# A change to a kernel

A Trainium2 kernel in raw Bass. Each change is traced through the code before it is run; then its result is given, and at the end why.

## The inputs

From the reference program:

~~~python
D_MODEL = 2048
BATCH = 1
SEQ = 256
DEPTH = 1
RMS_EPS = 1e-6
ATTN_HEADS = 16
ATTN_HEAD_DIM = 128
Q_LORA = 512
KV_LORA = 256
IDX_HEADS = 16
IDX_DIM = 64
INDEX_TOPK = 256
Q_BLOCK = 128
SSM_EXPAND = 2
SSM_INNER = SSM_EXPAND * D_MODEL
SSM_HEAD_DIM = 64
SSM_HEADS = SSM_INNER // SSM_HEAD_DIM
SSM_GROUPS = 8
SSM_HEADS_PER_GROUP = SSM_HEADS // SSM_GROUPS
SSM_STATE = 128
SSM_CONV = 4
SSM_CONV_DIM = SSM_INNER + 2 * SSM_GROUPS * SSM_STATE
SSM_CHUNK = 256
PEER_HEADS = 8
PEER_NKEYS = 128
PEER_EXPERTS = PEER_NKEYS * PEER_NKEYS
PEER_KEY_DIM = 128
PEER_TOPK = 16
PEER_BLOCK = 128
IN_WIDTHS = (Q_LORA, KV_LORA, IDX_DIM, IDX_HEADS, SSM_INNER, SSM_CONV_DIM, SSM_HEADS, D_MODEL, D_MODEL)
IN_WIDTH = sum(IN_WIDTHS)
IN_OFFSETS = tuple(int(o) for o in np.cumsum(IN_WIDTHS)[:-1])
kernel_name = "hybrid_dsa_mamba2_peer_block"
_drawn_inputs = setup_inputs
def setup_inputs(seed: int = 0) -> dict:
    key = jax.random.key(seed)
    ks = jax.random.split(key, 26)
    L = DEPTH
    f32 = jnp.float32
    def nrm(k, shape, fan_in):
        return jax.random.normal(k, shape, f32) * (fan_in ** -0.5)
    def gain(k, n):
        return 1.0 + 0.02 * jax.random.normal(k, (L, n), f32)
    dt0 = jnp.exp(jax.random.uniform(ks[13], (L, SSM_HEADS), f32, minval=float(np.log(1e-3)), maxval=float(np.log(1e-1))))
    return {
        "x": jax.random.normal(ks[0], (BATCH, SEQ, D_MODEL), f32),
        "g_norm1": gain(ks[1], D_MODEL),
        "w_in": nrm(ks[2], (L, D_MODEL, IN_WIDTH), D_MODEL),
        "g_cq": gain(ks[3], Q_LORA),
        "g_ckv": gain(ks[4], KV_LORA),
        "w_uq": nrm(ks[5], (L, Q_LORA, ATTN_HEADS * ATTN_HEAD_DIM), Q_LORA),
        "w_ukv": nrm(ks[6], (L, KV_LORA, ATTN_HEADS * 2 * ATTN_HEAD_DIM), KV_LORA),
        "g_qn": gain(ks[7], ATTN_HEAD_DIM),
        "g_kn": gain(ks[8], ATTN_HEAD_DIM),
        "w_iq": nrm(ks[9], (L, Q_LORA, IDX_HEADS * IDX_DIM), Q_LORA),
        "w_o_attn": nrm(ks[10], (L, ATTN_HEADS * ATTN_HEAD_DIM, D_MODEL), ATTN_HEADS * ATTN_HEAD_DIM),
        "conv_w": nrm(ks[11], (L, SSM_CONV, SSM_CONV_DIM), SSM_CONV),
        "conv_b": 0.02 * jax.random.normal(ks[12], (L, SSM_CONV_DIM), f32),
        "dt_bias": dt0 + jnp.log(-jnp.expm1(-dt0)),
        "a_log": jnp.log(jax.random.uniform(ks[14], (L, SSM_HEADS), f32, minval=1.0, maxval=16.0)),
        "d_skip": 1.0 + 0.1 * jax.random.normal(ks[15], (L, SSM_HEADS), f32),
        "g_ssm": gain(ks[16], SSM_INNER),
        "w_o_ssm": nrm(ks[17], (L, SSM_INNER, D_MODEL), SSM_INNER),
        "w_out": nrm(ks[18], (L, D_MODEL, D_MODEL), D_MODEL),
        "g_norm2": gain(ks[19], D_MODEL),
        "w_peer_q": nrm(ks[20], (L, D_MODEL, PEER_HEADS * 2 * PEER_KEY_DIM), D_MODEL),
        "peer_keys": nrm(ks[21], (L, PEER_HEADS, 2, PEER_NKEYS, PEER_KEY_DIM), PEER_KEY_DIM),
        "peer_u": nrm(ks[22], (L, PEER_EXPERTS, D_MODEL), D_MODEL),
        "peer_v": nrm(ks[23], (L, PEER_EXPERTS, D_MODEL), PEER_HEADS),
    }
def setup_inputs(seed=0):
    import zlib
    import numpy as np
    out = dict(_drawn_inputs(seed))
    spreads = {}
    factors = {'g_cq': 3.142,
     'g_ckv': 5.605,
     'g_qn': 6.281,
     'g_kn': 7.519,
     'g_ssm': 16.726,
     'conv_b': 3.958,
     'g_norm2': 7.468}
    for name, (base, spread) in spreads.items():
        noise = np.random.default_rng([zlib.crc32(name.encode()), seed]).standard_normal(out[name].shape)
        drawn = base * np.exp(spread * noise) if base else spread * noise
        out[name] = __import__('jax').numpy.asarray(drawn.astype(out[name].dtype))
    for name, factor in factors.items():
        out[name] = (out[name] * factor).astype(out[name].dtype)
    return out
~~~

## The kernel

This version passes the check below. Parts that the changes do not touch are left out, as marked.

~~~python
from contextlib import ExitStack
import concourse.bass as bass
from concourse import mybir
ALU = mybir.AluOpType
ACT = mybir.ActivationFunctionType
AX = mybir.AxisListType
# ... lines 7 to 12 stand in the diff
PIECE_KC = 2
RING = 4
AHEAD = RING - 1
# ... lines 16 to 21 stand in the diff
EPS = 1e-6
RSQRT_MAGIC = float(0x5F3759DF)
class Steps:
    def __init__(self, eng, sem):
        self.eng, self.sem, self.n, self.offset = eng, sem, 0, 0
    def mark(self, instruction):
        instruction.then_inc(self.sem, 1)
        self.n += 1
        return self.n
    def wait(self, n=None):
        self.eng.wait_ge(self.sem, self.offset + (self.n if n is None else n))
    def wait_apart(self, passed):
        self.wait()
        self.eng.sem_inc(passed, 1)
    def enter(self, index, per_trip, first=0):
        self.n -= first * per_trip
        self.start, self.per = self.n, per_trip
        self.offset, self.first = index * per_trip, first
# ... lines 40 to 42 left out
def hybrid_block(nc, x, g_norm1, w_in, g_cq, g_ckv, w_uq, w_ukv, g_qn, g_kn, w_iq, w_o_attn,
                 conv_w, conv_b, dt_bias, a_log, d_skip, g_ssm, w_o_ssm, w_out,
                 g_norm2, w_peer_q, peer_keys, peer_u, peer_v, out):
    T, D = x.shape[1], x.shape[2]
    NT = T // P
    KC = D // P
# ... lines 49 to 54 left out
    SH = dt_bias.shape[1]
    INNER = g_ssm.shape[1]
    SG = 8
    GH = SH // SG
    SHD = INNER // SH
# ... lines 60 to 63 left out
    PH = peer_keys.shape[1]
    NK = peer_keys.shape[3]
    PK = 16
# ... lines 67 to 76 left out
    KP = KC // PIECE_KC
# ... lines 78 to 88 left out
    G_P = 4 * KP
    n_wout = n_ssm + SG * G_P
    n_pq = n_wout + 4 * KP
    n_all = n_pq + 4 * KP
# ... lines 93 to 96 left out
    top = [(nc.sbuf_base + 63) // 64 * 64]
    most = [0]
    def sb(name, shape, dtype=F32):
        size = 4
        for s in shape[1:]:
            size *= s
        t = nc.alloc_sbuf_tensor_at(name, shape, dtype, offset=top[0])
        top[0] += (size + 31) // 32 * 32
        most[0] = max(most[0], top[0])
        return t
# ... lines 107 to 125 left out
    r_act = top[0]
    act_hi = sb("act_hi", [P, KC, T], F32R)
    act_lo = sb("act_lo", [P, KC, T], F32R)
# ... lines 129 to 134 stand in the diff
    r_after_bc = top[0]
    attn_hi = sb("attn_hi", [P, HEADS, T], F32R)
    attn_lo = sb("attn_lo", [P, HEADS, T], F32R)
    r_after_attn = top[0]
# ... lines 139 to 160 left out
    top[0] = r_qi
# ... lines 162 to 164 left out
    top[0] = r_attn_end
# ... lines 166 to 168 left out
    top[0] = r_after_bc
    x_sb = sb("x_sb", [P, NT, D])
    x_junk = sb("x_junk", [P, D])
    rows = sb("rows", [P, 3, P])
    cqn = sb("cqn", [P, NT, QL])
    assert top[0] <= r_after_attn
    top[0] = r_attn_end
    ckvn = sb("ckvn", [P, NT, KVL])
    kidx2 = sb("kidx2", [P, NT, 2, IDXD])
    sp = sb("sp", [P, 8, NT * SH])
    x_junk2 = sb("x_junk2", [P, D])
    qi_lo = sb("qi_lo", [P, IDXH * IDXD // P, T], F32R)
    top[0] = r_after_bc
# ... lines 182 to 184 left out
    r_after_y = top[0]
# ... lines 186 to 202 left out
    UNITS = NT * PH
    top[0] = r_after_y
    x1 = sb("x1", [P, NT, D])
    r_keys = top[0]
    keys = sb("keys", [P, 2 * PH, P])
    top[0] = r_keys
    h2 = sb("h2", [P, NT, D])
    keys_t = sb("keys_t", [P, 2 * PH, NK])
    r_late = top[0]
    top[0] = r_bc
# ... lines 213 to 216 left out
    top[0] = r_after_bc
# ... lines 218 to 229 left out
    g_max = sb("g_max", [P, UNITS])
    g_sum = sb("g_sum", [P, UNITS])
    g_inv = sb("g_inv", [P, UNITS])
    eid = sb("eid", [P, UNITS, PK], U32)
    gate = sb("gate", [P, UNITS, PK])
    dots = sb("dots", [P, 2, PK])
# ... lines 236 to 243 stand in the diff
    top[0] = r_ident_end
    cand = sb("cand", [P, 2, PK, PK])
    pick = sb("pick", [P, 2, PK, PK])
    assert top[0] <= r_consts
    top[0] = r_act
# ... lines 249 to 254 stand in the diff
    with ExitStack() as ctx:
        def sem(name):
            return ctx.enter_context(nc.semaphore(name))
        acc = [ctx.enter_context(nc.psum_tensor(f"acc{i}", [P, 2, BANK], F32)) for i in "AB"]
        A, B = acc
        small = ctx.enter_context(nc.psum_tensor("small", [P, 2, BANK], F32))
        pair_d = ctx.enter_context(nc.psum_tensor("pair_d", [P, 2, BANK], F32))
        raw_landed = [sem(f"raw_landed{i}") for i in range(RING)]
        hi_split = sem("hi_split")
        lo_split = sem("lo_split")
        w_used = sem("w_used")
        acc_free_act = sem("acc_free_act")
        acc_free_dve = sem("acc_free_dve")
        small_full = sem("small_full")
        small_free_act = sem("small_free_act")
# ... lines 270 to 278 left out
        pool_passed = sem("pool_passed")
# ... lines 280 to 322 left out
        h2_ready = sem("h2_ready")
        unit_ids = sem("unit_ids")
        top_ready = sem("top_ready")
        gate_exp = sem("gate_exp")
        u_landed = [sem(f"u_landed{i}") for i in range(U_RING)]
        v_landed = [sem(f"v_landed{i}") for i in range(V_RING)]
        u_free = sem("u_free")
# ... lines 330 to 332 left out
        gelued = sem("gelued")
        weighed = sem("weighed")
        scaled = sem("scaled")
# ... lines 336 to 341 stand in the diff
        U_idx = U_first + 4
        U_cum = U_idx + IDXH
        U_attn = U_cum + 1
# ... lines 345 to 348 left out
        G_U, G_ACT, G_DVE = 4, 2, 2
        sf_act_g, sf_dve_g = sf_act_j + J * J_ACT, sf_dve_j + J * J_DVE
        U_late = U_ssm + SG * G_U
        sf_act_l, sf_dve_l = sf_act_g + SG * G_ACT, sf_dve_g + SG * G_DVE
# ... lines 353 to 358 left out
        af_dve_l, af_act_l = af_dve_g + 5 * SG, af_act_g + 2 * SG
# ... lines 360 to 368 left out
        def top_units(u):
            return range(2 * u, 2 * u + 2) if u < 8 else range(0)
# ... lines 371 to 377 left out
        def v_freed(r):
            return v_groups(r if r < V_IN_U else r + U_RING)
        def v_slot(n):
            if V_IN_U <= n < V_IN_U + U_RING:
                return u_slots[:, n - V_IN_U, :]
            return v_slots[:, v_ring(n) % V_RING, :]
        def v_landing(n):
# ... lines 385 to 390 stand in the diff
                    + sum(m % RING == k % RING and m <= k for m in gates))
        class At:
            def __init__(self, k, index=0, per=0):
# ... lines 394 to 396 left out
            def count(self, add=0):
# ... lines 398 to 411 left out
        def done(eng, at):
            eng.wait_ge(w_used, at.count(1))
        block = ctx.enter_context(nc.Block())
        @block.sync
        def _(sp):
            for t in range(NT):
                sp.dma_start(x_sb[:, t, :], x[0, t * P:(t + 1) * P, :]).then_inc(x_landed[t], 16)
            def piece(n, local, w, row0, col0, width=BANK):
                slot = local % RING
                if not (isinstance(n, int) and n < RING):
                    sp.wait_ge(lo_split, n - RING + 1)
                src = w[0, bass.ds(row0, PIECE_KC * P), bass.ds(col0, width)]
                sp.dma_start(w_raw[:, slot, :, 0:width],
                             src.rearrange("(k p) n -> p k n", p=P)).then_inc(raw_landed[slot], 16)
            def full_block(n, local, w, col0, width=BANK):
                for j in range(KP):
                    piece(n + j, local + j, w, j * PIECE_KC * P, col0, width)
            def gate_block(n, local, g):
                for j in range(KP):
                    slot = (local + j) % RING
# ... lines 432 to 439 left out
            for j in range(KP):
# ... lines 441 to 443 left out
                sp.dma_start(w_raw[:, n % RING, :, IN2 - SH:IN2],
                             src.rearrange("(k p) n -> p k n", p=P)).then_inc(raw_landed[n % RING], 16)
            for i, v in enumerate((dt_bias, a_log, d_skip)):
                sp.dma_start(steps_bc[:, i, :], v[0:1, :].broadcast_to([P, SH])).then_inc(steps_landed, 16)
# ... lines 448 to 462 left out
            for i, (b, k) in enumerate(YA_ORDER):
                piece(n_ya + i, i, w_o_attn, k * PIECE_KC * P, b * BANK)
            with sp.Fori(0, SG) as g:
                n = g * G_P + n_ssm
                full_block(n, 0, w_in, g * BANK + c_xbc)
                full_block(n + KP, KP, w_in, g * BANK + c_z)
                gate_block(n + 2 * KP, 2 * KP, g)
# ... lines 470 to 485 stand in the diff
            steps = Steps(pool, pool_step)
            def select(t, pattern, base, channel, fill):
                steps.wait()
                return pool.affine_select(out=t, in_=t, pattern=pattern, compare_op=ALU.is_ge, fill=fill,
                                          base=base, channel_multiplier=channel)
            steps.mark(pool.memset(ident[:, :], 0.0))
# ... lines 492 to 497 left out
            steps.wait()
            steps.mark(pool.affine_select(out=ident[:, :], in_=ident[:, :], compare_op=ALU.not_equal, fill=1.0,
                                          base=0, pattern=[[-1, P]], channel_multiplier=1))
# ... lines 501 to 508 left out
            steps.wait()
# ... lines 510 to 515 left out
            for n in range(n_bc0, n_bc0 + POOL_SPLITS):
                slot = n % RING
# ... lines 518 to 533 left out
            with pool.Fori(0, SG) as g:
# ... lines 535 to 542 left out
                pool.wait_ge(small_free_act, g * G_ACT + (sf_act_g + G_ACT))
# ... lines 544 to 552 left out
            for d in range(4):
                cols = slice(d * BANK, (d + 1) * BANK)
                pool.wait_ge(acc_free_dve, af_dve_l - 4 + d + 1)
                steps.mark(pool.tensor_tensor(yb[:, :, cols], yb[:, :, cols], gate_b[:, :, cols], ALU.mult))
                steps.wait()
                pool.tensor_tensor(ya[:, :, cols], ya[:, :, cols], yb[:, :, cols], ALU.add).then_inc(mixed, 1)
            pool.wait_ge(small_free_dve, sf_dve_l)
            pool.wait_ge(acc_free_dve, af_dve_l)
            for t in range(NT):
                pool.dma_start(x1[:, t, :], x[0, t * P:(t + 1) * P, :]).then_inc(late_landed[0], 16)
            pool.dma_start(keys[:, :, :], peer_keys[0].rearrange("h c k d -> k (h c) d")).then_inc(late_landed[1], 16)
            pool.dma_start(gain2[:, :], g_norm2[0:1, :].broadcast_to([P, D])).then_inc(late_landed[2], 16)
            def gather_u(u, k):
                n = PK * u + k
                if n >= U_RING:
# ... lines 568 to 575 stand in the diff
                    pool.wait_ge(lo_split, n_all - 2 * (1 - n))
                elif n < 6:
                    pool.wait_ge(w_used, n_all - 2 * (1 - n % 2))
                elif n < V_RING:
                    pool.wait_ge(h2_ready, NT)
                    pool.wait_ge(small_full, U_late + 20 + 4 * NT)
                if V_IN_U <= n < V_IN_U + U_RING:
                    pool.wait_ge(u_free, PK * UNITS - U_RING + n - V_IN_U + 1)
                    pool.sem_inc(pool_passed, 1)
                elif n >= V_RING:
# ... lines 586 to 594 stand in the diff
                gather_u(n // PK, n % PK)
            for n in range(PK):
                if n in FIRST_V_AT:
# ... lines 598 to 603 left out
            for n in range(len(FIRST_V_AT), PK * UNITS):
# ... lines 605 to 612 left out
                if V_IN_U - U_RING <= n < V_IN_U:
                    if n == V_IN_U - U_RING:
                        pool.wait_ge(v_ids, UNITS)
                    gather_v(n + U_RING)
        @block.scalar
        def _(act):
            def split(at):
                slot = at.k % RING
# ... lines 621 to 726 left out
            def trip(j, last=False):
# ... lines 728 to 737 left out
                for k in range(2):
                    tick(at(2 + k))
                    done(act, at(2 + k))
                    ps = (A if k == 0 else B)[:, :, :].rearrange("p t (h n) -> p t h n", h=2)
# ... lines 742 to 861 left out
            def spread_ids(u):
                act.wait_ge(unit_ids, u + 1)
                for g in range(4):
                    for i in range(4):
                        ins = act.activation(v_eid[i * GROUP:(i + 1) * GROUP, u, :, g],
                                             eid[g * GROUP:(g + 1) * GROUP, u, 4 * i:4 * i + 4], ACT.Copy)
                ins.then_inc(v_ids, 1)
            def query_scores(b):
                for t in range(NT):
                    full(U_late + 20 + NT * b + t)
                    act.activation(sc[t][:, 4 * b:4 * b + 4, :].rearrange("p c k -> p (c k)"),
                                   small[:, t, :], ACT.Copy, scale=rstd[:, t:t + 1]).then_inc(small_free_act, 1)
            for n in range(4 * KP):
# ... lines 875 to 886 left out
                if k == KP - 1:
                    done(act, At(n_pq + n))
                    act.activation(qp[:, b % 2].rearrange("p c t -> p (c t)"),
                                   (A if b % 2 == 0 else B)[:, :, :].rearrange("p b n -> p (b n)"),
                                   ACT.Copy).then_inc(acc_free_act, 1)
            query_scores(3)
            def spread_blocks():
                for g in range(4):
                    for i in range(4):
                        yield slice(i * GROUP, (i + 1) * GROUP), slice(g * GROUP, (g + 1) * GROUP), g, slice(4 * i, 4 * i + 4)
            def spread_gates(u):
                act.wait_ge(scaled, u + 1)
# ... lines 899 to 905 stand in the diff
                act.wait_ge(u_free, PK * (u + 1))
# ... lines 907 to 924 stand in the diff
            def split(at):
                slot = at.k % RING
                dve.wait_ge(hi_split, at.count(1))
                w = width_of(at)
                dve.tensor_tensor(w_lo[:, slot, :, 0:w], w_raw[:, slot, :, 0:w], w_hi[:, slot, :, 0:w].bitcast(F32),
# ... lines 930 to 933 left out
            def step(instruction):
                steps.mark(instruction)
                steps.wait()
# ... lines 937 to 1158 left out
            with dve.Fori(0, SG) as g:
# ... lines 1160 to 1217 left out
                for d in range(4):
# ... lines 1219 to 1221 left out
                    ps = (A, B, A, pair_d)[d]
# ... lines 1223 to 1231 left out
            for n in range(4 * KP):
# ... lines 1233 to 1238 left out
                if k == KP - 1:
# ... lines 1240 to 1242 left out
                    cols = slice(b * BANK, (b + 1) * BANK)
                    dve.tensor_tensor(x1[:, :, cols], x1[:, :, cols], (A, B)[b % 2][:, :, :],
                                      ALU.add).then_inc(acc_free_dve, 1)
            def top_experts(units, between):
                t, h, n = units[0] // PH, units[0] % PH, len(units)
                now = slice(units[0] % 8, units[0] % 8 + n)
                all_units = slice(units[0], units[0] + n)
                def wait():
                    steps.wait_apart(dve_passed)
# ... lines 1252 to 1280 left out
                wait()
                steps.mark(dve.tensor_copy(pair_f[:, 0:n, :, :], pair_hl[:, 0:n, :, :]))
                between()
                wait()
# ... lines 1285 to 1289 left out
                wait()
# ... lines 1291 to 1293 left out
                wait()
# ... lines 1295 to 1298 left out
                wait()
                dve.scalar_tensor_tensor(eid[:, all_units, :], part[:, 0, 0:n, :], float(NK), part[:, 1, 0:n, :],
                                         ALU.mult, ALU.add).then_inc(unit_ids, n)
            def some_dots(u, first, n):
                for k in range(first, first + n):
# ... lines 1304 to 1318 stand in the diff
                                  ALU.mult).then_inc(shared, 1)
                if u >= 2:
                    dve.wait_ge(v_free, 4 * (u - 1))
                dve.wait_ge(shared, u + 1)
                dve.tensor_tensor(weight[:, u % 2, :, :, :].rearrange("p q g i -> p (q g) i"),
                                  block_ident[:, :].unsqueeze(1).broadcast_to([P, PK, GROUP]),
                                  share_s[:, u % 2, :, :].rearrange("p q g -> p (q g)").unsqueeze(2)
# ... lines 1326 to 1339 stand in the diff
                    tick(At(n_pq + ticked[0]))
                    ticked[0] += 1
            ticked = [0]
            for n in range(FIRST_TOP + 1):
# ... lines 1344 to 1346 left out
                if n == 2:
# ... lines 1348 to 1350 left out
                    dve.sem_inc(rstd2_ready, 1)
                    dve.wait_ge(late_landed[2], 16)
                    dve.wait_ge(small_free_act, sf_act_l + 4)
                    dve.wait_ge(acc_free_dve, af_dve_l + 4)
                if 3 <= n < 3 + NT:
                    t = n - 3
                    dve.scalar_tensor_tensor(h2[:, t, :], x1[:, t, :], rstd[:, t:t + 1], gain2[:, :],
                                             ALU.mult, ALU.mult).then_inc(h2_ready, 1)
# ... lines 1359 to 1361 left out
            dve.wait_ge(h2_ready, NT)
# ... lines 1363 to 1384 left out
            for u in range(1, UNITS):
                some_dots(u, 0, 4)
                if u >= 2:
# ... lines 1388 to 1393 stand in the diff
                    some_dots(u, dotted[0], n)
                    dotted[0] += n
# ... lines 1396 to 1404 stand in the diff
            def piece(at, width, acc_out, hi, lo, kc, first, last, channels):
                slot = at.k % RING
                pe.wait_ge(lo_split, at.count(1))
                for i in range(PIECE_KC):
                    start, stop = first and i == 0, last and i == PIECE_KC - 1
                    if channels:
                        for c in range(4):
                            o = chan(acc_out, c)
                            wh = w_hi[:, slot, i, c * P:(c + 1) * P]
                            wl = w_lo[:, slot, i, c * P:(c + 1) * P]
                            ah, al = hi[:, kc + i, :], lo[:, kc + i, :]
                            pe.matmul(o, wh, ah, start=start and c % 2 == 0, stop=False, skip_group_check=True)
                            pe.matmul(o, wh, al, start=False, stop=False, skip_group_check=True)
                            ins = pe.matmul(o, wl, ah, start=False, stop=stop, skip_group_check=True)
                    else:
                        for t in range(NT):
                            o = acc_out[:, t, 0:width]
                            wh, wl = w_hi[:, slot, i, 0:width], w_lo[:, slot, i, 0:width]
                            ah, al = hi[:, kc + i, t * P:(t + 1) * P], lo[:, kc + i, t * P:(t + 1) * P]
                            pe.matmul(o, ah, wh, start=start, stop=False)
                            pe.matmul(o, ah, wl, start=False, stop=False)
                            ins = pe.matmul(o, al, wh, start=False, stop=stop)
                ins.then_inc(w_used, 1)
# ... lines 1428 to 1430 left out
            def transpose_to(out, in_, n=P):
                return pe.transpose(out, in_, ident[0:n, 0:n])
# ... lines 1433 to 1599 left out
            with pe.Fori(0, SG) as g:
# ... lines 1601 to 1625 left out
                for i in range(GH):
                    cols = slice(i * SHD, (i + 1) * SHD)
# ... lines 1628 to 1664 left out
            for n in range(4 * KP):
# ... lines 1666 to 1678 left out
                if b and k in X1_AT:
                    if n == KP + X1_AT[0]:
                        pe.wait_ge(small_free_act, sf_act_l + 4)
                    turn_x1(2 * (b - 1) + X1_AT.index(k))
            def key_scores(b):
                pe.wait_ge(acc_free_act, af_act_l + b + 1)
                for t in range(NT):
                    if b:
                        pe.wait_ge(small_free_act, sf_act_l + 4 + NT * (b - 1) + t + 1)
# ... lines 1688 to 1691 left out
            for n in range(4 * KP):
                b, k = n // KP, n % KP
                if n == 0:
                    pe.wait_ge(acc_free_dve, af_dve_l + 3)
# ... lines 1696 to 1698 left out
                if k == 0 and b:
                    pe.wait_ge(acc_free_dve, af_dve_l + 4)
                if k == 0 and b >= 2:
                    pe.wait_ge(acc_free_act, af_act_l + b - 1)
                piece(At(n_pq + n), BANK, (A, B)[b % 2], q_act_hi, q_act_lo, PIECE_KC * k, k == 0, k == KP - 1, True)
                if n < 2:
                    turn_x1(6 + n)
# ... lines 1706 to 1711 stand in the diff
                pe.wait_ge(weighed, u + 1)
                for q in range(4):
                    n = PK * u + 4 * q
                    together = 4 if n < V_PAIRS else 2
                    for first in range(0, 4, together):
                        group = range(first, first + together)
                        for g in group:
                            pe.wait_ge(*v_landing(n + g))
                        for c in range(4):
                            ps = ((A, B), (small, pair_d))[t][c // 2]
                            for g in group:
                                ins = pe.matmul(ps[g * GROUP:(g + 1) * GROUP, c % 2, :], weight[:, u % 2, q, g, :],
                                                v_slot(n + g)[:, c * BANK:(c + 1) * BANK],
                                                start=h == 0 and q == 0, stop=h == PH - 1 and q == 3)
                            if n + first == PK * UNITS - 2:
# ... lines 1727 to 1732 stand in the diff
_OUTS = [((1, 256, 2048), "float32")]
def kernel(**inputs):
    import numpy as _np
# ... lines 1736 to 1751 left out
~~~

## The check

Each version is built for the chip and then run in the instruction-level simulator with its race detector on. The run must end, and the outputs must be finite and agree with the reference within bounds. A version can fail by a data race, a semaphore race, a deadlock, NaN or inf, wrong values, a read of memory that it has not written, or a refusal by the build. The simulator fills memory that was never written with NaN and refuses most reads of bytes that still belong to an earlier tile. The race detector takes semaphore waits and drains, with what follows from them, as order. Queue order serves between TensorE's matmuls and transposes, except in the row-tile case below; on another engine it does not order a compute instruction's write after an earlier compute instruction's read, whatever the distance. It also counts as data races, when nothing orders them, two engines on one PSUM bank and 32-partition quadrant, reads included; two matmuls from different row tiles of one tiling mode into one bank and quadrant; and two Pool instructions in which different Q7 cores both read or both write the same 16 partitions, the cores being counted from each operand's start partition. A wait on an engine's compute instruction covers its earlier compute instructions. Most reads of SBUF or PSUM bytes last written under another tensor's name are refused, padding included.

## Change 1, to the kernel above

~~~diff
--- before.py
+++ after.py
@@ -7,6 +7,7 @@
 F32 = mybir.dt.float32
 F32R = mybir.dt.float32r
 I32 = mybir.dt.int32
+BF16 = mybir.dt.bfloat16
 U32 = mybir.dt.uint32
 P = 128
 BANK = 512
@@ -16,6 +17,11 @@
 U_RING = 4
 V_RING = 8
 GROUP = 32
+DENSE = 16
+TURN = 4
+HOT = 8
+HOT_RING = 6
+CHUNK = 32
 NEG = -1.0e30
 FAR = 3.0e38
 TAKEN = -3.4e38
@@ -129,6 +135,7 @@
     w_raw = sb("w_raw", [P, RING, PIECE_KC, BANK])
     w_hi = sb("w_hi", [P, RING, PIECE_KC, BANK], F32R)
     w_lo = sb("w_lo", [P, RING, PIECE_KC, BANK], F32R)
+    r_conv = top[0]
     conv_g = sb("conv_g", [P, TAPS + 1, 4])
     r_bc = top[0]
     bc_t = sb("bc_t", [P, 2 * SG, T])
@@ -236,8 +243,37 @@
     gelu_s = sb("gelu_s", [P, 2, PK // 4, 4])
     share_s = sb("share_s", [P, 2, PK // 4, 4])
     gm_s = sb("gm_s", [P, 2, PK // 4, 4])
+    gate_m = sb("gate_m", [P, UNITS, PK])
+    iota_k = sb("iota_k", [P, NK])
+    iota_ki = sb("iota_ki", [P, NK], I32)
     assert top[0] <= r_after_y
+    FIRST_DENSE = (NK - DENSE) * NK
+    PICKS = PH * PK
+    x1_dram = nc.dram_tensor("x1_dram", (T, D), F32, kind="Internal").ap()
+    assert DENSE * T <= NT * D and NT * PICKS == UNITS * PK
+    top[0] = r_after_y
+    dense_a = sb("dense_a", [P, DENSE, T])
+    top[0] = r_after_bc
+    h2_t = sb("h2_t", [P, KC, T])
+    r_dense = top[0]
+    dense_raw = sb("dense_raw", [P, 2, D])
+    top[0] = r_after_bc
+    x1_back = sb("x1_back", [P, NT, D])
+    top[0] = r_dense
+    hot = sb("hot", [P, HOT_RING, HOT, NK])
+    top[0] = r_keys + NT * D * 4
+    r_keys_t = top[0]
+    u_t = sb("u_t", [P, 2, TURN * P])
+    dot_junk = sb("dot_junk", [P, D], BF16)
+    top[0] = r_keys_t
+    hot_gate = sb("hot_gate", [P, 2, CHUNK, DENSE])
     top[0] = r_late
+    pick_hl = sb("pick_hl", [P, 2, UNITS * PK], U32)
+    pick_hlf = sb("pick_hlf", [P, 2, UNITS * PK])
+    pick_t = sb("pick_t", [P, 6, P])
+    assert top[0] <= r_late + 2 * PH * NK * 4
+    top[0] = r_late
+    assert r_dense + HOT_RING * HOT * NK * 4 <= r_after_bc + 2 * KC * T * 4 + 2 * PH * NK * 4
     sc = [sc_first, sb("sc_last", [P, 2 * PH, NK])]
     v_eid = sb("v_eid", [P, UNITS, PK // 4, 4], U32)
     weight = sb("weight", [P, 2, PK // 4, 4, GROUP])
@@ -249,6 +285,7 @@
     u_slots = sb("u_slots", [P, U_RING, D])
     r_v = top[0]
     v_slots = sb("v_slots", [P, V_RING, D])
+    assert (r_conv - r_v) % (4 * D) == 0
     assert r_v == r_act + 2 * KC * T * 4 and 2 * D * 4 == RING * PIECE_KC * BANK * 4
     assert U_RING * D * 4 <= 2 * KC * T * 4
     assert top[0] <= r_after_bc and most[0] <= nc.sbuf_usable_end, most[0]
@@ -336,6 +373,24 @@
         merged = sem("merged")
         summed = sem("summed")
         stored = sem("stored")
+        spilled = sem("spilled")
+        x1_landed = sem("x1_landed")
+        dense_landed = [sem(f"dense_landed{i}") for i in range(2)]
+        iota_ready = sem("iota_ready")
+        h2_turned = sem("h2_turned")
+        h2_copied = sem("h2_copied")
+        ut_full = sem("ut_full")
+        ut_copied = sem("ut_copied")
+        ut_used = sem("ut_used")
+        d_taken = sem("d_taken")
+        picks_ready = sem("picks_ready")
+        picks_turned = sem("picks_turned")
+        picks_back = sem("picks_back")
+        hot_gated = sem("hot_gated")
+        hot_ready = sem("hot_ready")
+        hot_used = sem("hot_used")
+        a_ready = sem("a_ready")
+        dense_used = sem("dense_used")
         U_turn_x = 1
         S0_dve = 1 + 8
         U_first = 9
@@ -385,6 +440,13 @@
             if V_IN_U <= n < V_IN_U + U_RING:
                 return u_landed[n - V_IN_U], (PK * UNITS // U_RING + 1) * 16
             return v_landed[v_ring(n) % V_RING], (v_ring(n) // V_RING + 1) * 16
+        U_TURNS = D // (TURN * P)
+        CHUNKS = T // CHUNK
+        HOTS = CHUNK // HOT
+        PICKS_AT, CHUNKS_AT, DENSE_V_AT = 33, 36, 44
+        MERGE_DOT, HOT_DOT, GATED_LAG = 151, 164, 11
+        def dense_u(period):
+            return period // 2 if period < 2 * DENSE and period % 2 else None
         def gate_loads(trips, k):
             gates = range(2 * KP, 3 * KP)
             return (trips * sum(m % RING == k % RING for m in gates)
@@ -470,16 +532,38 @@
                 for d in range(4):
                     for k in range(2):
                         piece(n + 3 * KP + 2 * d + k, 2 * d + k, w_o_ssm, g * BANK + k * PIECE_KC * P, d * BANK)
-            for base, w in ((n_wout, w_out), (n_pq, w_peer_q)):
-                with sp.Fori(0, 2) as d:
-                    for k in range(2):
-                        full_block(d * (2 * KP) + (base + k * KP), k * KP, w, d * (2 * BANK) + k * BANK)
-            sp.wait_ge(merged, 2)
-            sp.dma_start(out[0, 0:P, :], x1[:, 0, :]).then_inc(stored, 16)
+            with sp.Fori(0, 2) as d:
+                for k in range(2):
+                    full_block(d * (2 * KP) + (n_wout + k * KP), k * KP, w_out, d * (2 * BANK) + k * BANK)
+            for i in range(4 * KP):
+                piece(n_pq + i, i, w_peer_q, i % KP * PIECE_KC * P, i // KP * BANK)
+                if i == RING + 2:
+                    sp.wait_ge(acc_free_dve, af_dve_l + 4)
+                    for t in range(NT):
+                        sp.dma_start(x1_dram[t * P:(t + 1) * P, :], x1[:, t, :]).then_inc(spilled, 16)
+            def dense_block(table, i):
+                rows = slice(FIRST_DENSE + i * NK, FIRST_DENSE + (i + 1) * NK)
+                sp.dma_start(dense_raw[:, i % 2, :], table[0, rows, :]).then_inc(dense_landed[i % 2], 16)
+            sp.wait_ge(w_used, n_all)
+            for i in range(DENSE):
+                if i >= 2:
+                    sp.wait_ge(ut_full, U_TURNS * (i - 1))
+                dense_block(peer_u, i)
+            sp.wait_ge(ut_used, U_TURNS * DENSE)
+            sp.wait_ge(spilled, 16 * NT)
+            for t in range(NT):
+                sp.dma_start(x1_back[:, t, :], x1_dram[t * P:(t + 1) * P, :]).then_inc(x1_landed, 16)
+            sp.wait_ge(hot_used, CHUNKS * HOTS)
+            for i in range(DENSE):
+                if i >= 2:
+                    sp.wait_ge(dense_used, i - 1)
+                dense_block(peer_v, i)
+            sp.wait_ge(merged, 4)
+            sp.dma_start(out[0, 0:P, :], x1_back[:, 0, :]).then_inc(stored, 16)
             for c in range(4):
                 cols = slice(c * BANK, (c + 1) * BANK)
-                sp.wait_ge(merged, 2 + c + 1)
-                sp.dma_start(out[0, P:2 * P, cols], x1[:, 1, cols]).then_inc(stored, 16)
+                sp.wait_ge(merged, 4 + c + 1)
+                sp.dma_start(out[0, P:2 * P, cols], x1_back[:, 1, cols]).then_inc(stored, 16)
             sp.wait_ge(stored, 16 * 5)
         @block.gpsimd
         def _(pool):
@@ -568,8 +652,8 @@
                     pool.wait_ge(u_free, n - U_RING + 1)
                     pool.sem_inc(pool_passed, 1)
                 pool.indirect_dma_start(u_slots[:, n % U_RING, :], None, peer_u[0],
-                                        bass.IndirectOffsetOnAxis(ap=eid[:, u, k:k + 1], axis=0)
-                                        ).then_inc(u_landed[n % U_RING], 16)
+                                        bass.IndirectOffsetOnAxis(ap=eid[:, u, k:k + 1], axis=0),
+                                        bounds_check=FIRST_DENSE - 1, oob_is_err=False).then_inc(u_landed[n % U_RING], 16)
             def gather_v(n):
                 u, m = n // PK, n % PK
                 if n < 2:
@@ -586,9 +670,14 @@
                     pool.wait_ge(v_free, v_freed(v_ring(n) - V_RING))
                     pool.sem_inc(pool_passed, 1)
                 pool.indirect_dma_start(v_slot(n), None, peer_v[0],
-                                        bass.IndirectOffsetOnAxis(ap=v_eid[:, u, m // 4, m % 4:m % 4 + 1], axis=0)
-                                        ).then_inc(v_landing(n)[0], 16)
+                                        bass.IndirectOffsetOnAxis(ap=v_eid[:, u, m // 4, m % 4:m % 4 + 1], axis=0),
+                                        bounds_check=FIRST_DENSE - 1, oob_is_err=False).then_inc(v_landing(n)[0], 16)
             pool.wait_ge(w_used, n_pq)
+            steps.mark(pool.memset(v_slots[:, (r_conv - r_v) // (4 * D), 0:(r_bc - r_conv) // 4], 0.0))
+            steps.mark(pool.iota(iota_ki[:, :], pattern=[[1, NK]], base=0, channel_multiplier=0))
+            steps.wait()
+            pool.sem_inc(pool_passed, 1)
+            pool.tensor_copy(iota_k[:, :], iota_ki[:, :]).then_inc(iota_ready, 1)
             def next_u(n):
                 if n % PK == 0:
                     pool.wait_ge(unit_ids, n // PK + 1)
@@ -899,7 +988,7 @@
                 if u >= 2:
                     act.wait_ge(weighed, u - 1)
                 for lanes, tokens, g, picks in spread_blocks():
-                    act.activation(gm_s[lanes, u % 2, :, g], gate[tokens, u, picks], ACT.Copy)
+                    act.activation(gm_s[lanes, u % 2, :, g], gate_m[tokens, u, picks], ACT.Copy)
             def unit_gelu(u):
                 if u:
                     spread_gates(u)
@@ -907,18 +996,51 @@
                 for lanes, tokens, g, picks in spread_blocks():
                     ins = act.activation(gelu_s[lanes, u % 2, :, g], dots[tokens, u % 2, picks], ACT.Gelu)
                 ins.then_inc(gelued, 1)
-                if u == 0:
-                    spread_ids(1)
-                for v in top_units(u + 1):
+            def selected(u):
+                for v in top_units(u):
                     unit_softmax(v)
                     spread_ids(v)
+            def copy_h2(r):
+                act.wait_ge(h2_turned, r + 1)
+                act.activation(h2_t[:, 2 * r:2 * r + 2, :].rearrange("p c t -> p (c t)"), small[:, r % 2, :],
+                               ACT.Copy).then_inc(h2_copied, 1)
+            def dense_block(b):
+                for c in range(U_TURNS):
+                    n = U_TURNS * b + c
+                    act.wait_ge(ut_full, n + 1)
+                    if n >= 2:
+                        act.wait_ge(ut_used, n - 1)
+                    act.activation(u_t[:, n % 2, :], small[:, n % 2, :], ACT.Copy).then_inc(ut_copied, 1)
+                act.wait_ge(ut_used, U_TURNS * (b + 1))
+                act.activation(dense_a[:, b, :], pair_d[:, 0, b % 2 * T:(b % 2 + 1) * T], ACT.Gelu).then_inc(d_taken, 1)
+            def dense_blocks(period):
+                if dense_u(period) is not None:
+                    dense_block(dense_u(period))
+            def copy_picks():
+                act.wait_ge(picks_turned, 1)
+                act.activation(pick_t[:, 0:4, :].rearrange("p c t -> p (c t)"), A[:, 0, :], ACT.Copy).then_inc(picks_back, 1)
+                act.activation(pick_t[:, 4:6, :].rearrange("p c t -> p (c t)"), A[:, 1, 0:T], ACT.Copy).then_inc(picks_back, 1)
             for g in range(4):
                 lanes = slice(g * GROUP, (g + 1) * GROUP)
                 act.activation(block_ident[lanes, :], ident[lanes, lanes], ACT.Copy)
             spread_gates(0)
             unit_softmax(1)
+            unit_gelu(0)
+            spread_ids(1)
+            act.wait_ge(w_used, n_all)
+            for r in range(KC // 2):
+                copy_h2(r)
+            act.wait_ge(spilled, 16 * NT)
             for u in range(UNITS):
-                unit_gelu(u)
+                selected(u + 1)
+                for q in (0, 1):
+                    dense_blocks(4 * u + q)
+                if 4 * u + 1 == PICKS_AT:
+                    copy_picks()
+                if u + 1 < UNITS:
+                    unit_gelu(u + 1)
+                for q in (2, 3):
+                    dense_blocks(4 * u + q)
         @block.vector
         def _(dve):
             steps = Steps(dve, dve_step)
@@ -1304,15 +1426,22 @@
                     i = PK * u + k
                     dve.wait_ge(u_landed[i % U_RING], (i // U_RING + 1) * 16)
                     slot = u_slots[:, i % U_RING, :]
-                    dve.tensor_tensor_reduce(slot, slot, h2[:, u // PH, :], 1.0, 0.0, ALU.mult, ALU.add,
-                                             dots[:, u % 2, k:k + 1]).then_inc(u_free, 1)
+                    if i == PK:
+                        dve.wait_ge(small_free_act, sf_act_l + 4 + 4 * NT)
+                    if i >= PK:
+                        dve.wait_ge(u_free, i)
+                    dve.tensor_tensor_reduce(dot_junk[:, :] if i >= PK else slot, slot, h2[:, u // PH, :], 1.0, 0.0,
+                                             ALU.mult, ALU.add, dots[:, u % 2, k:k + 1]).then_inc(u_free, 1)
+                    after_dot(i)
             def scale_gates(units):
                 n = slice(units[0], units[-1] + 1)
                 dve.wait_ge(gate_exp, units[-1] + 1)
+                dve.wait_ge(unit_ids, units[-1] + 1)
                 step(dve.reciprocal(g_inv[:, n], g_sum[:, n]))
-                dve.tensor_tensor(gate[:, n, :], gate[:, n, :],
-                                  g_inv[:, n].unsqueeze(2).broadcast_to([P, len(units), PK]),
-                                  ALU.mult).then_inc(scaled, len(units))
+                step(dve.tensor_tensor(gate[:, n, :], gate[:, n, :],
+                                       g_inv[:, n].unsqueeze(2).broadcast_to([P, len(units), PK]), ALU.mult))
+                dve.scalar_tensor_tensor(gate_m[:, n, :], eid[:, n, :], float(FIRST_DENSE), gate[:, n, :],
+                                         ALU.is_lt, ALU.mult).then_inc(scaled, len(units))
             def weights_of(u):
                 dve.wait_ge(gelued, u + 1)
                 dve.tensor_tensor(share_s[:, u % 2, :, :], gelu_s[:, u % 2, :, :], gm_s[:, u % 2, :, :],
@@ -1326,14 +1455,68 @@
                                   .broadcast_to([P, PK, GROUP]), ALU.mult).then_inc(weighed, 1)
             def merge_first():
                 dve.wait_ge(v_free, 4 * PH)
+                dve.wait_ge(x1_landed, 16 * NT)
+                add_first()
+            def add_first():
                 for i, ps in enumerate((A, B)):
-                    cols = x1[:, 0, i * 2 * BANK:(i + 1) * 2 * BANK]
+                    cols = x1_back[:, 0, i * 2 * BANK:(i + 1) * 2 * BANK]
                     dve.tensor_tensor(cols, cols, ps[:, :, :].rearrange("p b n -> p (b n)"),
                                       ALU.add).then_inc(merged, 1)
+            def merge_dense():
+                dve.wait_ge(dense_used, DENSE)
+                dve.wait_ge(merged, 2)
+                add_first()
+            def picks_of():
+                ids = eid[:, :, :].rearrange("p u k -> p (u k)")
+                steps.mark(dve.tensor_scalar(pick_hl[:, 0, :], ids, 7, None, ALU.logical_shift_right))
+                step(dve.tensor_scalar(pick_hl[:, 1, :], ids, NK - 1, None, ALU.bitwise_and))
+                steps.mark(dve.tensor_scalar(pick_hlf[:, 0, :], pick_hl[:, 0, :], -float(NK - DENSE), None, ALU.add))
+                step(dve.tensor_copy(pick_hlf[:, 1, :], pick_hl[:, 1, :]))
+                dve.sem_inc(picks_ready, 1)
+            def gates_of(k):
+                now = slice(CHUNK * k % P, CHUNK * k % P + CHUNK)
+                t = CHUNK * k // P
+                hg = hot_gate[:, k % 2, :, :]
+                if k == 0:
+                    dve.wait_ge(ut_used, U_TURNS * DENSE)
+                    dve.wait_ge(picks_back, 2)
+                if k >= 2:
+                    dve.wait_ge(hot_used, HOTS * (k - 1))
+                step(dve.tensor_tensor(hg, pick_t[:, t, now].unsqueeze(2).broadcast_to([P, CHUNK, DENSE]),
+                                       iota_k[:, 0:DENSE].unsqueeze(1).broadcast_to([P, CHUNK, DENSE]), ALU.is_equal))
+                dve.tensor_tensor(hg, hg, pick_t[:, 4 + t, now].unsqueeze(2).broadcast_to([P, CHUNK, DENSE]),
+                                  ALU.mult).then_inc(hot_gated, 1)
+            def hot_of(j):
+                t, first = HOT * j // P, HOT * j % P
+                if j >= HOT_RING:
+                    dve.wait_ge(hot_used, j - HOT_RING + 1)
+                dve.tensor_tensor(hot[:, j % HOT_RING, :, :],
+                                  pick_t[:, 2 + t, first:first + HOT].unsqueeze(2).broadcast_to([P, HOT, NK]),
+                                  iota_k[:, :].unsqueeze(1).broadcast_to([P, HOT, NK]),
+                                  ALU.is_equal).then_inc(hot_ready, 1)
+            def weigh_dense(k):
+                dve.wait_ge(hot_used, HOTS * (k + 1))
+                a = dense_a[:, :, CHUNK * k:CHUNK * (k + 1)]
+                dve.tensor_tensor(a, a, (A, B)[k % 4 // 2][:, k % 2, 0:CHUNK * DENSE]
+                                  .rearrange("p (t b) -> p b t", b=DENSE), ALU.mult).then_inc(a_ready, 1)
+            def after_dot(i):
+                if i == MERGE_DOT:
+                    merge_first()
+                j = i - HOT_DOT
+                if 0 <= j < CHUNKS * HOTS:
+                    if j == 0:
+                        dve.wait_ge(iota_ready, 1)
+                    if j % HOTS == 0:
+                        gates_of(j // HOTS)
+                    hot_of(j)
+                if j >= GATED_LAG and (j - GATED_LAG) % HOTS == 0 and (j - GATED_LAG) // HOTS < CHUNKS:
+                    if j == GATED_LAG:
+                        dve.wait_ge(d_taken, DENSE)
+                    weigh_dense((j - GATED_LAG) // HOTS)
             def merge_last():
                 for c in range(4):
                     dve.wait_ge(summed, c + 1)
-                    cols = x1[:, 1, c * BANK:(c + 1) * BANK]
+                    cols = x1_back[:, 1, c * BANK:(c + 1) * BANK]
                     dve.tensor_tensor(cols, cols, (small, pair_d)[c // 2][:, c % 2, :], ALU.add).then_inc(merged, 1)
             def next_tick():
                 if ticked[0] < 4 * KP:
@@ -1388,6 +1571,8 @@
                     weights_of(u - 1)
                     if top_units(u - 1):
                         scale_gates(top_units(u - 1))
+                        if u == PH:
+                            picks_of()
                 dotted = [4]
                 def next_dots():
                     n = 1 if u == 1 else 2
@@ -1396,9 +1581,8 @@
                 if top_units(u):
                     top_experts(top_units(u), next_dots)
                 some_dots(u, dotted[0], PK - dotted[0])
-                if u == PH + 2:
-                    merge_first()
             weights_of(UNITS - 1)
+            merge_dense()
             merge_last()
         @block.tensor
         def _(pe):
@@ -1706,6 +1890,90 @@
                 if k == SCORES_AT and b:
                     key_scores(b - 1)
             key_scores(3)
+            def turn_h2(r):
+                if r >= 2:
+                    pe.wait_ge(h2_copied, r - 1)
+                for i in range(2):
+                    for t in range(NT):
+                        ins = transpose_to(small[:, r % 2, i * T + t * P:i * T + (t + 1) * P],
+                                           h2[:, t, (2 * r + i) * P:(2 * r + i + 1) * P])
+                ins.then_inc(h2_turned, 1)
+            def dense_dots(b):
+                def turn_u(c):
+                    n = U_TURNS * b + c
+                    if n >= 2:
+                        pe.wait_ge(ut_copied, n - 1)
+                    for i in range(TURN):
+                        first = (TURN * c + i) * P
+                        ins = transpose_to(small[:, n % 2, i * P:(i + 1) * P], dense_raw[:, b % 2, first:first + P])
+                    ins.then_inc(ut_full, 1)
+                pe.wait_ge(dense_landed[b % 2], (b // 2 + 1) * 16)
+                turn_u(0)
+                for c in range(U_TURNS):
+                    n = U_TURNS * b + c
+                    if c + 1 < U_TURNS:
+                        turn_u(c + 1)
+                    pe.wait_ge(ut_copied, n + 1)
+                    if c == 0 and b >= 2:
+                        pe.wait_ge(d_taken, b - 1)
+                    for i in range(TURN):
+                        kc = TURN * c + i
+                        ins = pe.matmul(pair_d[:, 0, b % 2 * T:(b % 2 + 1) * T], u_t[:, n % 2, i * P:(i + 1) * P],
+                                        h2_t[:, kc, :], start=kc == 0, stop=kc == KC - 1)
+                    ins.then_inc(ut_used, 1)
+            def turn_picks():
+                pe.wait_ge(picks_ready, 1)
+                pe.wait_ge(scaled, UNITS)
+                pe.wait_ge(merged, 2)
+                for c in range(2):
+                    for t in range(NT):
+                        at = (NT * c + t) * P
+                        transpose_to(A[:, 0, at:at + P], pick_hlf[:, c, t * PICKS:(t + 1) * PICKS])
+                for t in range(NT):
+                    ins = transpose_to(A[:, 1, t * P:(t + 1) * P],
+                                       gate[:, t * PH:(t + 1) * PH, :].rearrange("p u k -> p (u k)"))
+                ins.then_inc(picks_turned, 1)
+            def dense_gates(k):
+                if k == 0:
+                    pe.wait_ge(picks_back, 2)
+                if k >= 4:
+                    pe.wait_ge(a_ready, k - 3)
+                pe.wait_ge(hot_gated, k + 1)
+                o = (A, B)[k % 4 // 2][:, k % 2, :]
+                for j in range(HOTS * k, HOTS * (k + 1)):
+                    pe.wait_ge(hot_ready, j + 1)
+                    for i in range(HOT):
+                        n = (HOT * j + i) % CHUNK
+                        ins = pe.matmul(o[:, n * DENSE:(n + 1) * DENSE], hot[:, j % HOT_RING, i, :],
+                                        hot_gate[:, k % 2, n, :], start=True, stop=True)
+                    ins.then_inc(hot_used, 1)
+            def dense_sums(i):
+                if i == 0:
+                    pe.wait_ge(a_ready, CHUNKS)
+                pe.wait_ge(dense_landed[i % 2], (DENSE // 2 + i // 2 + 1) * 16)
+                for t in range(NT):
+                    for c in range(4):
+                        ps = ((A, B), (small, pair_d))[t][c // 2]
+                        ins = pe.matmul(ps[:, c % 2, :], dense_a[:, i, t * P:(t + 1) * P],
+                                        dense_raw[:, i % 2, c * BANK:(c + 1) * BANK],
+                                        start=t == 0 and i == 0, stop=t == 0 and i == DENSE - 1, skip_group_check=True)
+                ins.then_inc(dense_used, 1)
+            def beside(period):
+                if period == 0:
+                    pe.wait_ge(h2_ready, NT)
+                    for r in range(KC // 2):
+                        turn_h2(r)
+                    pe.wait_ge(h2_copied, KC // 2)
+                if dense_u(period) is not None:
+                    dense_dots(dense_u(period))
+                if period == 2 * DENSE - 1:
+                    pe.wait_ge(d_taken, DENSE)
+                if period == PICKS_AT:
+                    turn_picks()
+                if 0 <= period - CHUNKS_AT < CHUNKS:
+                    dense_gates(period - CHUNKS_AT)
+                if 0 <= period - DENSE_V_AT < DENSE:
+                    dense_sums(period - DENSE_V_AT)
             pe.wait_ge(small_free_act, sf_act_l + 4 + 4 * NT)
             for u in range(UNITS):
                 t, h = u // PH, u % PH
@@ -1727,6 +1995,7 @@
                                 ins.then_inc(summed, 1)
                         if n + first < PK * UNITS - 2:
                             ins.then_inc(v_free, 1)
+                    beside(4 * u + q)
 _INS = ["x", "g_norm1", "w_in", "g_cq", "g_ckv", "w_uq", "w_ukv", "g_qn", "g_kn", "w_iq", "w_o_attn",
         "conv_w", "conv_b", "dt_bias", "a_log", "d_skip", "g_ssm", "w_o_ssm", "w_out",
         "g_norm2", "w_peer_q", "peer_keys", "peer_u", "peer_v"]
~~~

### Trace

1. Hunks in order.
 - Constants and `BF16`. `r_conv` marks the end of the weight ring.
 - New tiles: `gate_m`, `iota_k`, `iota_ki` before `r_after_y`; `dense_a` on `x1`; `h2_t` then `x1_back` at `r_after_bc`; `dense_raw` then `hot` at `r_dense`; `u_t`/`dot_junk`, then `hot_gate`, on `keys_t`; `pick_*` on `sc_last`; DRAM `x1_dram`.
 - 18 semaphores and the period constants.
 - sync: the `w_peer_q` loop is unrolled; spill, dense loads, reload and new output waits are added.
 - gpsimd: `bounds_check` on both gathers, a memset and an iota.
 - scalar: `gate_m` is spread; h2, turned-u and pick copies; dense GELU.
 - vector: `dot_junk`, `gate_m`, picks, one-hots, `weigh_dense`, merges.
 - tensor: `beside(period)` after each quarter unit.

2. Sizes. `h2_t` is 16·256·4 = 16384 bytes, as is `x1_back`. `dense_raw` is 16384. `hot` is 6·8·128·4 = 24576, so it ends at `r_after_bc` + 40960, exactly the asserted 32768 + 8192. `u_t` is 4096, `dot_junk` 4096, and `keys_t` is 8192. `hot_gate` is 2·32·16·4 = 4096 and covers only `u_t`. The picks take 2048 + 2048 + 3072 = 7168 of 8192. All fit.

3. Is `x1` overwritten while needed? Sync waits `acc_free_dve, af_dve_l + 4` and spills. ACT waits `spilled, 16 * NT` before any GELU into `dense_a`. DVE's reads of `x1` for h2 precede `h2_ready`, which PE waits for before period 0's transposes, and ACT's `ut_full` wait follows those. The reload waits `ut_used` 4·16 = 64, so PE has finished with `h2_t` and `x1_back` may land. Closed.

4. Spill placement: does sync at `i == 6` block what DVE needs? DVE's last `w_out` add needs only `w_out` pieces, plus splits at most three ahead (to `n_pq + 2`). Pieces up to `n_pq + 6` are already issued. No cycle.

5. Dense dots and PSUM. Transposes alternate `small` banks; turn n waits `ut_copied` n − 1, which covers copy n − 2 in that bank. All dots use `pair_d` bank 0, in two halves. Can PE write block b while ACT's GELU reads block b − 1 in that same bank? The `d_taken, b - 1` wait does not cover block b − 1. However, `pe.wait_ge(ut_copied, n + 1)` with n = 4b comes before the first matmul. That count is raised by an ACT copy that follows the GELU of b − 1, and the wait covers the earlier ACT instruction. That line closes the bank conflict.

6. After block 15 at period 31, PE waits `d_taken, DENSE`. Unit 8 then writes `small` and `pair_d`, with `start` at its first quarter. Closed.

7. `dense_raw` reload: block i waits `ut_full` 4(i − 1), the end of block i − 2's transposes. Landings are 8 per slot in the first phase; the second waits (8 + i//2 + 1)·16. `hot` starts after `ut_used` 64, and the second phase after `hot_used` 32. These agree.

8. Picks. At DVE u = 8, units 14 and 15 have been scaled, so all ids exist and `sc_last` has been consumed. `eid >> 7` minus 112 is 0..15 for dense ids. The transposed layout is 0,1 = block, 2,3 = low key, 4,5 = gate. `gates_of` uses t and 4 + t, `hot_of` uses 2 + t. Each token's matmul gives [key, block], which `weigh_dense` rearranges to `p b t`, matching `dense_a`. `gate_m` keeps ids below 14336, and the dense part keeps the others, so no expert is counted twice.

9. Cycles around the merge. PE stops at period 33 for `merged` 2, given at dot 151 in u = 9. `weights_of(8)` comes after dot 147, so unit 8 can start on PE. ACT's `copy_picks` precedes `unit_gelu(9)`, which is needed only in u = 10. No cycle among these engines.

10. Chunks. j = 0 is dot 164, after `weights_of(9)`, so PE can reach period 36. `hot_of(15)` at dot 179 needs `hot_used` 10, chunk 2 at period 38, still unit 9. `hot_of(31)` at dot 195 needs 26, chunk 6 at period 42, unit 10, whose weights were issued in u = 11. `weigh_dense(7)` is at dot 203 and needs 32, from period 43. `dense_gates(4)` waits `a_ready` 1, so its bank has been read.

11. Period 44 holds PE until `a_ready` 8 at dot 203. By then v rows through 179 are consumed and an eight-slot ring admits v rows through 187. Pool must therefore issue u row 203 before v row 188. The interleaving lines are left out; nothing printed contradicts that lead.

12. Final sums. t = 0 restarts in A and B at i = 0, after `a_ready` 8. t = 1 has `start=False` and adds onto unit 8 onward, whose bits are set; the Trainium skill's PSUM page says a matmul without `first_mm` adds where the bit is set. Period 59 is u = 14, before `summed` in u = 15. `merge_dense` raises `merged` to 4, and sync waits for 4, then 5 to 8. Closed.

13. Skipped gather rows. An id of 14336 or more leaves its slot row unwritten. Is it NaN? `u_slots` lies on `act_hi`/`act_lo`, fully written and finite. `v_slots` lies on 48 KiB of weight buffers, then `conv_g` at slot 6, then `bc_t`. `conv_g` uses 80 of 96 bytes, so its padding was never written; the memset clears exactly those 96 bytes, and `steps.wait()` orders it before the gathers. Elsewhere stale values are finite and multiply a zero `gate_m`, giving zero. The first 16 in-place dots compound stale rows at most four times, still finite.

14. Are those skipped rows refused as bytes of another name? The gather names the whole slot as its destination. Whether the refusal counts the skipped rows as written by it is not shown in the code. This remains the main risk; the memset of only the 96 bytes of `conv_g` fits a run where the gather claims the rest.

15. `dot_junk` reuse: `dve.wait_ge(u_free, i)` orders successive writes, and the wait at i = 16 on `small_free_act` frees `keys_t`. The accumulator output `dots` is not bf16, only the discarded product is, and the Trainium skill gives VectorE FP32 internal compute.

16. Ranking: no certain fault was found. The residual risks are step 14 (G) and step 11 (D). The riskiest new access is PE writing `pair_d` bank 0 beside ACT's read, closed by `pe.wait_ge(ut_copied, n + 1)`. The forecast is a pass.

Verdict before the run: it passes the check (chance of passing: 70 in 100).

### Result

The version passed the check. It also gave the right result on a Trainium2 chip.

## Why change 1 passed

A near version produced NaN or inf:

~~~text
NonfiniteError: v_slots_172 has 40 nan elements, 0.06103515625%
~~~

From that version to this one:

~~~diff
--- before.py
+++ after.py
@@ -136,4 +136,5 @@
     w_hi = sb("w_hi", [P, RING, PIECE_KC, BANK], F32R)
     w_lo = sb("w_lo", [P, RING, PIECE_KC, BANK], F32R)
+    r_conv = top[0]
     conv_g = sb("conv_g", [P, TAPS + 1, 4])
     r_bc = top[0]
@@ -285,4 +286,5 @@
     r_v = top[0]
     v_slots = sb("v_slots", [P, V_RING, D])
+    assert (r_conv - r_v) % (4 * D) == 0
     assert r_v == r_act + 2 * KC * T * 4 and 2 * D * 4 == RING * PIECE_KC * BANK * 4
     assert U_RING * D * 4 <= 2 * KC * T * 4
@@ -672,4 +674,5 @@
                                         bounds_check=FIRST_DENSE - 1, oob_is_err=False).then_inc(v_landing(n)[0], 16)
             pool.wait_ge(w_used, n_pq)
+            steps.mark(pool.memset(v_slots[:, (r_conv - r_v) // (4 * D), 0:(r_bc - r_conv) // 4], 0.0))
             steps.mark(pool.iota(iota_ki[:, :], pattern=[[1, NK]], base=0, channel_multiplier=0))
             steps.wait()
@@ -1426,4 +1429,6 @@
                     if i == PK:
                         dve.wait_ge(small_free_act, sf_act_l + 4 + 4 * NT)
+                    if i >= PK:
+                        dve.wait_ge(u_free, i)
                     dve.tensor_tensor_reduce(dot_junk[:, :] if i >= PK else slot, slot, h2[:, u // PH, :], 1.0, 0.0,
                                              ALU.mult, ALU.add, dots[:, u % 2, k:k + 1]).then_inc(u_free, 1)
~~~

The place likeliest to break was a skipped gather row. With `bounds_check=FIRST_DENSE - 1, oob_is_err=False`, an id of 14336 or more leaves its partition of the slot as it was, and PE still multiplies that row by a zero weight. Zero times a finite value is harmless; zero times NaN is not.

`v_slots` starts 49152 bytes before `r_conv`, so slot 6 of 8192 bytes begins on `conv_g`. With four taps `conv_g` holds 80 bytes in a 96-byte allocation, so 16 bytes per partition were never written, and by the check's rule such memory is NaN. `pool.memset(v_slots[:, (r_conv - r_v) // (4 * D), 0:(r_bc - r_conv) // 4], 0.0)` clears those 24 floats, and `steps.wait()` precedes the gathers.

The near version lacks that memset. Its message, 40 NaN at 0.06103515625%, means 65536 elements, one 128 by 512 matmul operand. Forty is four padding floats on ten partitions, so likely ten skipped rows in slot 6; the message names the tile, not the slot. The rule comes from the check's text and the message. The near version on a chip: not run.

The trace in hindsight. Step 13 decided it: `conv_g` uses 80 of 96 bytes, the rest was never written, and the memset clears it before the gathers. The near version's message bears this out.

Step 1 is false in one count: "18 semaphores". There are 18 names, but `dense_landed` is a list of two, so 19 semaphores; nothing rested on it.

Step 14's doubt is settled for the checker: skipped rows were not refused as another tensor's bytes, and the near version met NaN, not a refusal. Step 11 rested on left-out Pool interleaving; the pass shows no hang there. Step 13 took four taps from the reference, since the value of `TAPS` in the kernel is left out.

To carry over. When a gather may skip rows into a buffer laid over older tiles, check that every byte beneath, alignment padding included, was written with finite values, because a zero weight does not remove NaN in a matmul.
